# A change to a kernel

A Trainium2 kernel in Tile. Each change is traced through the code before it is run; then its result is given, and at the end why.

## The inputs

From the reference program:

~~~python
D_MODEL = 1024
BATCH = 1
SEQ = 256
DEPTH = 1
N_MEM = 256
EPS = 1e-6
MLSTM_HEADS = 4
MLSTM_HEAD_DIM = D_MODEL // MLSTM_HEADS
MLSTM_DIM = MLSTM_HEADS * MLSTM_HEAD_DIM
MLSTM_CHUNK = 128
CONV_WIDTH = 4
SGU_GROUPS = 8
SGU_GROUP_DIM = D_MODEL // SGU_GROUPS
SGU_DIM = SGU_GROUPS * SGU_GROUP_DIM
SGU_CHUNK = 128
N_BRANCH = 2
IN_WIDTHS = (2 * MLSTM_DIM, MLSTM_DIM, MLSTM_DIM, MLSTM_HEADS, MLSTM_HEADS, SGU_DIM, SGU_DIM, N_BRANCH * D_MODEL)
IN_DIM = sum(IN_WIDTHS)
SPLIT_POINTS = tuple(int(s) for s in np.cumsum(IN_WIDTHS)[:-1])
XATTN_HEADS = 4
XATTN_HEAD_DIM = D_MODEL // XATTN_HEADS
XATTN_DIM = XATTN_HEADS * XATTN_HEAD_DIM
MOE_GROUPS = 4
EXPERTS_PER_GROUP = 8
N_EXPERTS = MOE_GROUPS * EXPERTS_PER_GROUP
MOE_TOPK = 2
EXPERT_FF = D_MODEL // 2
MOE_BLOCK = 128
GRID_W = 64
CTX_LEN = 256
D_HYENA = 512
HYENA_ORDER = 2
FILTER_EMB = 33
FILTER_WIDTH = 64
FILTER_TARGET = 1e-2
FAST_DECAY_PCT = 0.3
SLOW_DECAY_PCT = 1.5
N_HEADS = 4
HEAD_DIM = 64
def setup_inputs(seed=0):
    out = dict(first_inputs(seed))
    for name, value in second_inputs(seed + 1).items():
        if name != "x":
            out[name + "_2"] = value
    return out
def setup_inputs(seed=0):
    import zlib
    import numpy as np
    out = dict(_drawn_inputs(seed))
    spreads = {}
    factors = {'norm_mix_g': 3.42,
     'b_gate': 8.0,
     'conv_b': 48.899,
     'mh_norm_g': 4.691,
     'sgu_norm_g': 5.064,
     'b_s': 4.104,
     'norm_x_g': 7.07,
     'norm_mem_g': 8.0,
     'b_rg': 64.0,
     'b_re': 37.744,
     'norm_f_g': 8.532,
     'b_ada_2': 3.325,
     'g_mix_post_2': 34.407,
     'g_ffn_pre_2': 2.725,
     'g_ffn_post_2': 36.074,
     'hy_conv_b_2': 28.69,
     'hy_f_b1_2': 18.183,
     'hy_f_b2_2': 19.125,
     'hy_f_b3_2': 4.639,
     'hy_f_freq_2': 25.343,
     'lambda_q1_2': 3.177,
     'lambda_k1_2': 170.824,
     'att_subln_g_2': 39.624,
     'norm_moe_g': 8.0,
     'w_rg': 3.051,
     'w_re': 3.004,
     'w1': 2.82,
     'g_mix_pre_2': 2.772,
     'hy_f_w1_2': 3.161,
     'hy_f_w2_2': 2.89,
     'hy_f_w3_2': 3.025,
     'lambda_q2_2': 8.0,
     'lambda_k2_2': 64.0}
    for name, (base, spread) in spreads.items():
        noise = np.random.default_rng([zlib.crc32(name.encode()), seed]).standard_normal(out[name].shape)
        drawn = base * np.exp(spread * noise) if base else spread * noise
        out[name] = __import__('jax').numpy.asarray(drawn.astype(out[name].dtype))
    for name, factor in factors.items():
        out[name] = (out[name] * factor).astype(out[name].dtype)
    return out
~~~

## The kernel

This version passes the check below. Parts that the changes do not touch are left out, as marked.

~~~python
import math
from contextlib import ExitStack
import numpy as np
import concourse.bass as bass
import concourse.tile as tile
from concourse import mybir
F32 = mybir.dt.float32
F32R = mybir.dt.float32r
BF16 = mybir.dt.bfloat16
I32 = mybir.dt.int32
AF = mybir.ActivationFunctionType
OP = mybir.AluOpType
AX = mybir.AxisListType
PSUM = bass.MemoryType.PSUM
P = 128
D = 1024
# ... lines 17 to 25 left out
WIDE = ("x", "mem", "w_in", "w_out", "w_xq", "w_xkv", "w_xo", "w1", "w3", "w2", "mh_norm_g", "sgu_norm_g", "b_gate", "b_if",
# ... lines 27 to 30 left out
def layout(inp):
# ... lines 32 to 36 left out
    g["l_wif"] = blocks(a["w_in"][0][:, 4096:4104])
    g["l_wr"] = blocks(np.concatenate([a["w_rg"][0], a["w_re"][0]], 1))
    g["l_br"] = np.concatenate([a["b_rg"][0], a["b_re"][0]])[None]
    g["l_wsT"] = a["w_s"][0].transpose(2, 0, 1)
# ... lines 41 to 79 left out
def body(nc, tc, I, out, dbg=None):
    with ExitStack() as ctx:
        _body(nc, tc, I, out, ctx, dbg or {})
def _body(nc, tc, I, out, ctx, dbg):
    V, A, G, T = nc.vector, nc.scalar, nc.gpsimd, nc.tensor
# ... lines 85 to 87 left out
    wk = ctx.enter_context(tc.tile_pool(name="wk", bufs=1))
    ps = ctx.enter_context(tc.tile_pool(name="ps", bufs=1, space=PSUM))
    def pool(name, side=None):
        kw = {"side": side} if side else {}
        return tc.tile_pool(name=name, bufs=1, reuse_waits="tile", **kw)
# ... lines 93 to 123 left out
    def wloads(wsrc, c0, n, KB=8):
        return [wload(wsrc[kb * P:(kb + min(4, KB - kb)) * P, c0:c0 + n], min(4, KB - kb), n) for kb in range(0, KB, 4)]
    def bcast(pl, src, n, off=0, eng=None, name=None, **kw):
        t = pl.tile([P, n], F32, name=name or "bc", **kw)
        (eng or nc.gpsimd).dma_start(t, bass.AP(tensor=src.tensor, offset=src.offset + off, ap=[[0, P], [1, n]]))
        return t
# ... lines 130 to 135 left out
    G.memset(nhalf, -0.5)
    w_in = I["w_in"][0]
    w_qk0 = [wtile(4, 512), wtile(4, 512)]
    def w_qk(k):
        return w_qk0[k // 4][:, k % 4:k % 4 + 2, :], w_in[k * P:(k + 2) * P, 0:512].rearrange("(k p) n -> p k n", p=P)
# ... lines 141 to 145 left out
    A.activation(wk.tile([P, 8], F32, name="warm", tag="rs8", bufs=4), nhalf, AF.Copy)
# ... lines 147 to 152 left out
    x = cst.tile([P, 2, D], F32, name="x")
# ... lines 154 to 159 left out
    bif = bcast(cst, I["b_if"], 8, name="bif")
    after, pend, last = [], [], {}
    def rsq(ss, k, mul, name="rs", pl=None):
# ... lines 163 to 166 left out
        G.tensor_scalar(r, ss, mul, EPS, op0=OP.mult, op1=OP.add)
        last["pool"] = G.tensor_tensor(r, r, nhalf[:, :k], op=OP.pow)
        return r
    def junk():
        return wk.tile([P, D], BF16, name="junk", tag="junk", bufs=1)
# ... lines 172 to 176 left out
    def hilo(hi, lo, src, sc=1.0):
        A.activation(hi, src, AF.Copy, scale=sc)
        V.scalar_tensor_tensor(lo, src, sc, f(hi), op0=OP.mult, op1=OP.subtract)
    def lo_of(lo, hi, src, g_, b):
        tb = wk.tile([P, S], F32, name="tb", tag="tb", bufs=1)[:, :lo.shape[1]]
        V.tensor_scalar(tb, src, g_, b, op0=OP.mult, op1=OP.add)
        V.tensor_tensor(lo, tb, f(hi), op=OP.subtract)
    def rows_of(dst, gcol):
        for hf in range(2):
            p = smp("rbc")
            for k in range(4):
                T.matmul(p[:, k * P:(k + 1) * P], gcol[:, 4 * hf + k:4 * hf + k + 1].to_broadcast([P, P]), ident,
# ... lines 189 to 196 left out
    def tr_split(src, KB, gcol=None, sc=1.0, bcol=None, hl=None, name="t", g="A"):
        hi, lo = hl if hl else (xTt(name + "h", g), xTt(name + "l", g))
        for kk in range(0, KB, 2):
# ... lines 200 to 203 left out
            for j in range(2):
# ... lines 205 to 207 left out
                else:
                    last["hi"] = A.activation(hi[:, k, :], pv[:, j, :], AF.Identity, bias=bcol[:, k:k + 1], scale=gcol[:, k:k + 1])
                    lo_of(lo[:, k, :], hi[:, k, :], pv[:, j, :], gcol[:, k:k + 1], bcol[:, k:k + 1])
        return hi, lo
    def split(w, n, place=None):
# ... lines 213 to 217 left out
        with tc.issue_after(last["sq"].ins) if "sq" in last else ExitStack():
            last["act"] = A.activation(h[:, :n], w, AF.Copy)
        last["dve"] = V.tensor_tensor(l[:, :n], w, f(h[:, :n]), op=OP.subtract)
        return h, l
    def dense(xh, xl, KB, ws, n, consume, ahead=None, tail=0):
        accs = [acc(), acc()]
        def products(k, t, h, l):
            s = slice(t * P, (t + 1) * P)
            p = accs[t][:, :n]
            T.matmul(p, xh[:, k, s], h[:, :n], start=k == 0, stop=False)
            T.matmul(p, xh[:, k, s], l[:, :n], start=False, stop=False)
            T.matmul(p, xl[:, k, s], h[:, :n], start=False, stop=k == KB - 1)
        held = []
        for k in range(KB):
            if ahead:
                ahead(k)
            held.append((k, split(ws[k // 4][:, k % 4, :], n)))
            if pend:
                pend.pop(0)()
            if k < KB - tail:
                for t in range(2):
                    products(k, t, *held[-1][1])
                held.pop()
            if k % 4 == 3 and after:
                after.pop(0)()
        for t in range(2):
            for k, hl in held:
                products(k, t, *hl)
            consume(t, accs[t][:, :n])
    def dense_T(xh, xl, KB, ws, n, consume, ahead=None):
        nb = n // P
        accs = [acc().rearrange("p (b s) -> p b s", b=2) for _ in range(0, nb, 2)]
        for k in range(KB):
            if ahead:
                ahead(k)
            h, l = split(ws[k // 4][:, k % 4, :], n)
            if pend:
                pend.pop(0)()
            for b in range(nb):
                s = slice(b * P, (b + 1) * P)
                p = accs[b // 2][:, b % 2, :]
                T.matmul(p, h[:, s], xh[:, k, :], start=k == 0 and b % 2 == 0, stop=False)
                T.matmul(p, h[:, s], xl[:, k, :], start=False, stop=False)
                T.matmul(p, l[:, s], xh[:, k, :], start=False, stop=k == KB - 1 and b in (nb - 1, b // 2 * 2 + 1))
            if k % 4 == 3 and after:
                after.pop(0)()
        for i, p in enumerate(accs):
            consume(i, p[:, :min(2, nb - 2 * i), :])
    def dense_tm(xh, xl, chunks, places, done=None):
        sp, i_ = [], 0
        for ws, n, _ in chunks:
            sp.append([])
            for k in range(8):
                sp[-1].append(split(ws[k // 4][:, k % 4, :], n, places[i_]))
                i_ += 1
        for t in range(2):
            s = slice(t * P, (t + 1) * P)
            for (ws, n, consume), hl in zip(chunks, sp):
                p = acc()[:, :n]
                for k, (h, l) in enumerate(hl):
                    T.matmul(p, xh[:, k, s], h[:, :n], start=k == 0, stop=False)
                    T.matmul(p, xh[:, k, s], l[:, :n], start=False, stop=False)
                    T.matmul(p, xl[:, k, s], h[:, :n], start=False, stop=k == 7)
                    if k % 4 == 3 and after:
                        after.pop(0)()
# ... lines 283 to 286 left out
        def place():
            return [pl.tile([P, 512], F32R, name=nm, tag=nm, bufs=bufs) for nm in ("sh", "sl")]
        return [place] * n
    def tr_t(src, t, hi, lo, gcol, bcol):
        s = slice(t * P, (t + 1) * P)
        for kk in (0, 4):
            p = tpp()
            for j in range(4):
                T.transpose(p[:, j * P:(j + 1) * P], src[:, (kk + j) * P:(kk + j + 1) * P], ident)
            for j in range(4):
                k = kk + j
                pj = p[:, j * P:(j + 1) * P]
                A.activation(hi[:, k, s], pj, AF.Identity, bias=bcol[:, k:k + 1], scale=gcol[:, k:k + 1])
                lo_of(lo[:, k, s], hi[:, k, s], pj, gcol[:, k:k + 1], bcol[:, k:k + 1])
    def copy_to(dst, **kw):
        def c(t, p):
            A.activation(dst[:, t, :], p, AF.Copy, **{k: v[:, t:t + 1] for k, v in kw.items()})
        return c
    mx = mixctx.enter_context(pool("mx"))
    def big(name, shape=(P, 2, D)):
        return mx.tile(list(shape), F32, name=name, tag="big", bufs=6)
    xh, xl = xTt("xmh", "A"), xTt("xml", "A")
    def x_hilo(k):
        hilo(xh[:, k, :], xl[:, k, :], xT0[:, k, :], col["norm_mix_g"][:, k:k + 1])
    for k in range(2):
        x_hilo(k)
    cbm = mx.tile([P, I["c_b"].shape[1]], F32, name="cbm")
    nc.sync.dma_start(cbm, I["c_b"])
    triu, maskT, maskN, sel127, nident = (cbm[:, k * P:(k + 1) * P] for k in range(5))
    rx = rsq(sumsq(x), 2, 1.0 / D, name="rx", pl=mx)
    rxh = mx.tile([P, 2], F32, name="rxh")
    V.tensor_scalar(rxh, rx, 0.5, None, op0=OP.mult)
    adac = cst.tile([P, 48, 2], F32, name="adac")
    mods = cst.tile([P, 7, 8], F32, name="mods")
    bada = col["b_ada_2"]
    def cond(pl, names):
        t = pl.tile([P, len(names), D], F32, name="cb")
        for i_, nm in enumerate(names):
            nc.gpsimd.dma_start(t[:, i_, :], bass.AP(tensor=I[nm].tensor, offset=I[nm].offset, ap=[[0, P], [1, D]]))
        return t
    def ada_steps(cb, n0, n1, k, tile_, ahead):
        w = {}
        ns = list(range(n0, n1, k))
        def load(i_):
            if i_ < len(ns):
                w[i_] = tile_()
                nc.gpsimd.dma_start(w[i_], I["l_waT"][ns[i_] * P:(ns[i_] + k) * P, :].rearrange("(k p) n -> p k n", p=P))
        def first():
            with tc.issue_after(last["act"].ins):
                A.activation(cb, cb, AF.Silu)
            with tc.issue_after(last["pool"].ins):
                for i_ in range(ahead):
                    load(i_)
        def step(i_):
            for b in range(k):
                n = ns[i_] + b
                for r_ in range(cb.shape[1]):
                    with tc.issue_after(last["dve"].ins):
                        V.scalar_tensor_tensor(junk(), w[i_][:, b, :], 1.0, cb[:, r_, :], op0=OP.mult, op1=OP.mult,
                                               accum_out=adac[:, n, r_:r_ + 1])
            load(i_ + ahead)
        return [first] + [lambda i_=i_: step(i_) for i_ in range(len(ns))]
    def make_mods():
        for r_ in range(2):
            V.tensor_tensor(adac[:, 0:16, r_], adac[:, 0:16, r_], bada[:, 0:16], op=OP.add)
            V.scalar_tensor_tensor(mods[:, r_, :], adac[:, 8:16, r_], 1.0, col["g_mix_pre_2"], op0=OP.add, op1=OP.mult)
            V.tensor_copy(mods[:, 5 + r_, :], adac[:, 0:8, r_])
    def make_mods2():
        V.tensor_tensor(adac[:, 16:40, 0], adac[:, 16:40, 0], bada[:, 16:40], op=OP.add)
        V.scalar_tensor_tensor(mods[:, 2, :], adac[:, 32:40, 0], 1.0, col["g_ffn_pre_2"], op0=OP.add, op1=OP.mult)
        V.tensor_tensor(mods[:, 3, :], adac[:, 16:24, 0], col["g_mix_post_2"], op=OP.mult)
    def make_mods3():
        V.tensor_tensor(adac[:, 40:48, 0], adac[:, 40:48, 0], bada[:, 40:48], op=OP.add)
        V.tensor_tensor(mods[:, 4, :], adac[:, 40:48, 0], col["g_ffn_post_2"], op=OP.mult)
    def none():
        pass
    with tc.issue_after(last["pool"].ins):
        cb = cond(mx, ("c_2", "c_ctx_2"))
    steps = ada_steps(cb, 0, 16, 1, lambda: wk.tile([P, 1, D], F32, name="waT", tag="xTB", bufs=2), 2)
    ada = [steps[0]] + [none] * 2
# ... lines 367 to 372 stand in the diff
        p = smp("row")
        for t in range(2):
            T.matmul(p[:, t * P:(t + 1) * P], src[:, t:t + 1].to_broadcast([P, P]), ident, start=True, stop=True)
        V.tensor_copy(dst, p[:, :S])
    def qk_chunk(ch):
        def c_qk(i_, p):
            if (ch, i_) == (0, 0):
                row_of(rxr, rx)
            qn = mx.tile([P, 2, S], F32, name="qn", tag="qn", bufs=2)
            def first():
                V.tensor_tensor(qn, p, rxr[:, None, :].to_broadcast([P, 2, S]), op=OP.mult)
            def conv(j):
                blk = ch * 4 + 2 * i_ + j
                pv = qn[:, j, :]
                y = mx.tile([P, S], F32, name="cy", tag="cy", bufs=3)
                A.activation(y, pv, AF.Identity, bias=cbc[:, blk:blk + 1], scale=cwc[:, 48 + blk:49 + blk])
                for tap_ in (2, 1, 0):
                    sh = 3 - tap_
                    V.scalar_tensor_tensor(y[:, sh:], pv[:, :S - sh], cwc[:, 16 * tap_ + blk:16 * tap_ + blk + 1],
                                           y[:, sh:], op0=OP.mult, op1=OP.add)
                A.activation((qT if blk < 8 else kT)[:, blk % 8, :], y, AF.Silu)
# ... lines 394 to 399 stand in the diff
    V.tensor_tensor(whl[:, :, 8:16], wif, f(whl[:, :, 0:8]), op=OP.subtract)
    def gate_logits():
        pz = smp("pz")
        for k in range(8):
            T.matmul(pz[0:16, :S], whl[:, k, :], xh[:, k, :], start=k == 0, stop=False)
            T.matmul(pz[0:8, :S], whl[:, k, 0:8], xl[:, k, :], start=False, stop=k == 7)
        zT = mx.tile([16, S], F32, name="zT")
        V.tensor_copy(zT, pz[0:16, :S])
        p = tpp()
        for t in range(2):
            T.transpose(p[:, 16 * t:16 * t + 16], zT[:, t * P:(t + 1) * P], ident[0:16, 0:16])
        pv = p[:, 0:32].rearrange("p (t n) -> p t n", t=2)
        zl = mx.tile([P, 2, 8], F32, name="zl")
        V.tensor_copy(zl, pv[:, :, 8:16])
        V.tensor_tensor(z, pv[:, :, 0:8], zl, op=OP.add)
        for t in range(2):
# ... lines 416 to 422 stand in the diff
    A.activation(sp, sp, AF.Exp, scale=-1.0)
    A.activation(sp, sp, AF.Ln, bias=1.0)
    lf = mx.tile([P, 2, 4], F32, name="lf")
    V.scalar_tensor_tensor(lf, zf, 0.0, sp, op0=OP.min, op1=OP.subtract)
    pb = smp("pb")
    T.matmul(pb[:, :8], triu, lf.rearrange("p c h -> p (c h)"), start=True, stop=True)
    b_ = mx.tile([P, 2, 4], F32, name="b_")
    V.tensor_copy(b_.rearrange("p c h -> p (c h)"), pb[:, :8])
    a_ = mx.tile([P, 2, 4], F32, name="a_")
    V.tensor_tensor(a_, zi, b_, op=OP.subtract)
    cm = mx.tile([P, 2, 4], F32, name="cm")
    for c in range(2):
        pa = smp("pa")
        for h in range(4):
            T.matmul(pa[:, h * P:(h + 1) * P], a_[:, c, h:h + 1].to_broadcast([P, P]), ident, start=True, stop=True)
        am = mx.tile([P, 4, P], F32, name="am", tag="am", bufs=1)
        V.tensor_tensor(am, pa.rearrange("p (h s) -> p h s", h=4), maskN[:, None, :].to_broadcast([P, 4, P]), op=OP.add)
        V.tensor_reduce(cm[:, c, :], am, AX.X, OP.max)
    M_ = mx.tile([P, 2, 4], F32, name="M_")
    mt = mx.tile([P, 2, 4], F32, name="mt")
    V.tensor_scalar(M_[:, 0, :], cm[:, 0, :], 0.0, None, op0=OP.max)
    V.tensor_tensor(mt[:, 0, :], b_[:, 0, :], M_[:, 0, :], op=OP.add)
    pl_ = smp("pl")
    T.matmul(pl_[:, 0:4], sel127, M_[:, 0, :], start=True, stop=True)
    T.matmul(pl_[:, 4:8], sel127, mt[:, 0, :], start=True, stop=True)
    ml = mx.tile([P, 2, 4], F32, name="ml")
    V.tensor_copy(ml.rearrange("p c h -> p (c h)"), pl_[:, :8])
    V.tensor_tensor(M_[:, 1, :], cm[:, 1, :], ml[:, 1, :], op=OP.max)
    V.tensor_tensor(mt[:, 1, :], b_[:, 1, :], M_[:, 1, :], op=OP.add)
    ex = mx.tile([P, 2, 4], F32, name="ex")
    V.tensor_tensor(ex[:, 0, :], a_[:, 0, :], ml[:, 0, :], op=OP.subtract)
    V.tensor_tensor(ex[:, 1, :], ml[:, 1, :], M_[:, 1, :], op=OP.subtract)
    A.activation(ex, ex, AF.Exp)
    em = mx.tile([P, 2, 4], F32, name="em")
    A.activation(em, mt, AF.Exp, scale=-1.0)
    ws, iw = ex[:, 0, :], ex[:, 1, :]
    DT = []
    for c in range(2):
        pm = smp("pm")
        for h in range(4):
            T.matmul(pm[:, h * P:(h + 1) * P], M_[:, c, h:h + 1].to_broadcast([P, P]), nident, start=True, stop=True)
        dt = mx.tile([P, 4, P], F32, name="dt%d" % c)
        V.tensor_tensor(dt, pm.rearrange("p (h s) -> p h s", h=4), maskT[:, None, :].to_broadcast([P, 4, P]), op=OP.add)
# ... lines 466 to 488 stand in the diff
        psd = smp("psd")
        s = slice(c * P, (c + 1) * P)
        for h in range(4):
            for db in range(2):
                T.matmul(psd[:, h * P:(h + 1) * P], kT[:, 2 * h + db, s], qT[:, 2 * h + db, s], start=db == 0, stop=db == 1)
        sd = mx.tile([P, 4, P], F32, name="sd%d" % c)
        V.scalar_tensor_tensor(sd, psd.rearrange("p (h s) -> p h s", h=4), 1.0 / 16, DT[c], op0=OP.mult, op1=OP.mult)
        SD.append(sd)
    for h in range(4):
        pk = tpp()
# ... lines 499 to 505 stand in the diff
            T.matmul(pc[:, :257], kw[:, db * P:(db + 1) * P], vv[:, 0, h, :], start=True, stop=True)
            A.activation(C[:, db, :], pc[:, :257], AF.Copy)
        pn = smp("pn0")
        T.matmul(pn[:, :257], SD[0][:, h, :], vv[:, 0, h, :], start=True, stop=True)
        A.activation(num[:, 0, h, :], pn[:, :257], AF.Copy)
        pi = smp("pi")
        for db in range(2):
            T.matmul(pi[:, :257], qT[:, 2 * h + db, P:S], C[:, db, :], start=db == 0, stop=db == 1)
        it = mx.tile([P, 257], F32, name="it", tag="it", bufs=1)
        A.activation(it, pi[:, :257], AF.Copy, scale=iw[:, h:h + 1])
        pn = smp("pn1")
        T.matmul(pn[:, :257], SD[1][:, h, :], vv[:, 1, h, :], start=True, stop=True)
        V.tensor_tensor(num[:, 1, h, :], pn[:, :257], it, op=OP.add)
    dd = mx.tile([P, 8], F32, name="dd")
    den = num[:, :, :, 256:257].rearrange("p c h o -> p (c h o)")
    V.scalar_tensor_tensor(dd, den, -1.0, den, op0=OP.mult, op1=OP.max)
    V.tensor_tensor(dd, dd, em.rearrange("p c h -> p (c h)"), op=OP.max)
    V.reciprocal(dd, dd)
    hs = mx.tile([P, 8], F32, name="hs")
    for c in range(2):
        for h in range(4):
# ... lines 527 to 533 stand in the diff
            def c_g(t, p, ch=ch, dst=dst):
                A.activation(dst[:, t, ch * 512:(ch + 1) * 512], p, AF.Gelu_apprx_tanh, scale=rx[:, t:t + 1])
            dense(xh, xl, 8, wloads(w_in, base + ch * 512, 512), 512, c_g)
        if dst is vn:
# ... lines 538 to 543 stand in the diff
                    q = 4 * c + h
                    V.scalar_tensor_tensor(ya[:, c, h * 256:(h + 1) * 256], num[:, c, h, :256], r2[:, q:q + 1],
                                           mhg[:, h * 256:(h + 1) * 256], op0=OP.mult, op1=OP.mult)
    for g in range(8):
        p = smp("pmix")
        gs = slice(g * P, (g + 1) * P)
        pv = p[:, :256].rearrange("p (c d) -> p c d", c=2)
        T.matmul(pv, wsT[:, g, :], vn[:, :, gs], start=True, stop=True)
        V.scalar_tensor_tensor(uu[:, :, gs], pv, col["b_s"][:, g:g + 1], uu[:, :, gs], op0=OP.add, op1=OP.mult)
    for ch in range(2):
        def c_o(t, p, ch=ch):
            th = mx.tile([P, 512], F32, name="tho", tag="tho", bufs=2)
            A.activation(th, p, AF.Tanh, scale=rxh[:, t:t + 1])
            y = ya[:, t, ch * 512:(ch + 1) * 512]
            V.scalar_tensor_tensor(y, th, 1.0, y, op0=OP.add, op1=OP.mult)
        dense(xh, xl, 8, wloads(w_in, 3072 + ch * 512, 512), 512, c_o)
    for br, dst in ((1, uu), (0, ya)):
        bg = bcast(mx, I["b_gate"], D, off=br * D, tag="gbc", bufs=2)
        for ch in range(2):
            def c_gt(t, p, ch=ch, dst=dst, bg=bg, br=br):
                s = slice(ch * 512, (ch + 1) * 512)
                th = mx.tile([P, 512], F32, name="tho", tag="tho", bufs=2)
                V.scalar_tensor_tensor(th, p, rx[:, t:t + 1], bg[:, s], op0=OP.mult, op1=OP.add)
                A.activation(th, th, AF.Tanh, scale=0.5)
                V.scalar_tensor_tensor(dst[:, t, s], th, 1.0, dst[:, t, s], op0=OP.add, op1=OP.mult)
                if br == 0:
                    V.scalar_tensor_tensor(ya[:, t, s], uu[:, t, s], 2.0, ya[:, t, s], op0=OP.mult, op1=OP.add)
            dense(xh, xl, 8, wloads(w_in, 6152 + br * D + ch * 512, 512), 512, c_gt)
    while after:
        after.pop(0)()
    yh, yl = tr_split(ya, 8, sc=0.25, name="y", g="B")
    mixctx.close()
    kvctx = ExitStack()
    pp2 = kvctx.enter_context(pool("pp2", "right"))
    kTc, vc = pp2.tile([P, 4, S], F32, name="kTc"), pp2.tile([P, 2, 512], F32, name="vc")
    wbctx = ExitStack()
    NB = 9
    wpB = wbctx.enter_context(tc.tile_pool(name="wpB", bufs=NB, side="right", reuse_waits="tile"))
    set_ring([wpA] * NA + [wpB] * NB)
    xactx = ExitStack()
    xa = xactx.enter_context(pool("xa"))
    def b8(name, shape=(P, 8, S)):
        return xa.tile(list(shape), F32, name=name, tag="b8", bufs=3)
    def add_x(ch):
        def c(t, p):
            xs = x[:, t, ch * 512:(ch + 1) * 512]
            V.tensor_tensor(xs, p, xs, op=OP.add)
        return c
    def to_T(dst, nat):
        for kk in (0, 2):
            V.tensor_copy(dst[:, kk:kk + 2, :], tr4(nat, kk))
    def xnat(name):
        return xa.tile([P, 2, 512], F32, name=name, tag="nat", bufs=1)
    later = {}
    for nm, chs in (("w_out", (0, 1)), ("w_xkv", (0,)), ("w_xq", (0, 1)), ("w_xkv", (1, 2, 3))):
        for ch in chs:
            later[nm, ch] = lambda nm=nm, ch=ch: wloads(I[nm][0], ch * 512, 512)
    order = [("w_out", 0), ("w_out", 1), ("w_xkv", 0), ("w_xq", 0), ("w_xq", 1), ("w_xkv", 1), ("w_xkv", 2), ("w_xkv", 3)]
    W = {k: later[k]() for k in order[:2]}
    memT, memn = b8("memT"), b8("memn", (P, 2, D))
    nc.sync.dma_start(memT, I["l_memT"].rearrange("p (k s) -> p k s", k=8))
    nc.sync.dma_start(memn, I["mem"][0].rearrange("(t p) d -> p t d", p=P))
    W.update({k: later[k]() for k in order[2:]})
    for ch in range(2):
        dense(yh, yl, 8, W["w_out", ch], 512, add_x(ch), tail=4 * ch)
    mh, ml_ = xTt("memh", "A"), xTt("meml", "A")
    with tc.issue_after(last["dve"].ins):
        for k in range(8):
            hilo(mh[:, k, :], ml_[:, k, :], memT[:, k, :], col["norm_mem_g"][:, k:k + 1])
    rm = rsq(sumsq(memn), 2, 1.0 / D, name="rm", pl=xa)
    kTx, vx, qTx = b8("kTx"), b8("vx", (P, 2, D)), b8("qTx")
    tap("x1", x)
    rx1 = rsq(sumsq(x), 2, 1.0 / D, name="rx1", pl=xa)
    sc1 = xa.tile([P, 2, 2], F32, name="sc1")
    for i_, c_ in enumerate((-1.0 / 16, 1.0 / 16)):
        G.tensor_scalar(sc1[:, i_, :], rx1, c_, None, op0=OP.mult)
    xh, xl = tr_split(x, 8, col["norm_x_g"], name="xx", g="B")
    def keys(ch):
        nat = xnat("knat")
        dense(mh, ml_, 8, W["w_xkv", ch], 512, copy_to(nat, scale=rm))
        to_T(kTx[:, 4 * ch:4 * ch + 4, :], nat)
    def queries(ch):
        def c_xq(i_, p):
            A.activation(qTx[:, 4 * ch + 2 * i_:4 * ch + 2 * i_ + 2, :], p, AF.Copy)
        dense_T(xh, xl, 8, W["w_xq", ch], 512, c_xq)
    def softmax(ch):
        for h in (2 * ch, 2 * ch + 1):
# ... lines 631 to 640 left out
            for t in range(2):
                pe = xa.tile([P, S], F32, name="pe", tag="pe", bufs=2)
                A.activation(pe, pv[:, t, :], AF.Exp, bias=mxx[:, 0, t:t + 1], scale=sc1[:, 1, t:t + 1],
# ... lines 644 to 657 left out
    wxo = [wloads(I["w_xo"][0], ch * 512, 512) for ch in range(2)]
    wck = [wloads(I["w_in_2"][0], 2048 + ch * 512, 512) for ch in range(2)]
    for ch in range(2, 4):
        dense(mh, ml_, 8, W["w_xkv", ch], 512, copy_to(vx[:, :, (ch - 2) * 512:(ch - 1) * 512], scale=rm))
# ... lines 662 to 669 left out
    cx = b8("cx", (P, 2, D))
    for t in range(2):
        nc.gpsimd.dma_start(cx[:, t, :], I["ctx_2"][0, t * P:(t + 1) * P, :])
    rc = rsq(sumsq(cx), 2, 1.0 / D)
# ... lines 674 to 676 left out
    for ch in range(2):
        dense(oh, ol, 8, wxo[ch], 512, add_x(ch))
# ... lines 679 to 684 left out
    brt = bcast(mo, I["l_br"], 36, name="brt")
# ... lines 686 to 694 left out
    for kk in range(0, 8, 2):
        pv = tr4(x, kk)
        A.activation(xmT[:, kk, :], pv[:, 0, :], AF.Copy, scale=g_moe[:, kk:kk + 1])
        V.tensor_scalar(xmT[:, kk + 1, :], pv[:, 1, :], g_moe[:, kk + 1:kk + 2], None, op0=OP.mult)
    rxm = rsq(sumsq(x), 2, 1.0 / D, name="rxm", pl=mo)
# ... lines 700 to 703 left out
    xnh, xnl = (xTt(n, "A", F32R, (P, 2, D)) for n in ("xnh", "xnl"))
    for t in range(2):
        A.activation(xnh[:, t, :], x[:, t, :], AF.Copy, scale=rxm[:, t:t + 1])
# ... lines 707 to 712 left out
    def first_max(src, dst, desc, shape, name):
# ... lines 714 to 716 left out
        return m, [
            lambda: V.tensor_reduce(m, src, AX.X, OP.max),
            lambda: V.tensor_tensor(dst, src, m[tuple(ax)].to_broadcast([P] + shape), op=OP.is_equal),
            lambda: V.tensor_tensor(dst, dst, desc, op=OP.mult),
            lambda: V.tensor_reduce(w, dst, AX.X, OP.max),
            lambda: V.tensor_tensor(dst, dst, w[tuple(ax)].to_broadcast([P] + shape), op=OP.is_equal)]
# ... lines 723 to 729 left out
    d8 = desc32[:, None, None, 0:8].to_broadcast([P, 2, 4, 8])
    gmx, s0 = first_max(gl, goh, desc4[:, None, :].to_broadcast([P, 2, 4]), [2, 4], "fg")
# ... lines 732 to 739 left out
    gb4 = goh[:, :, :, None].to_broadcast([P, 2, 4, 8])
    for k in range(2):
        V.tensor_tensor(E4[k], E4[k], gb4, op=OP.mult)
# ... lines 743 to 751 left out
    with tc.issue_after(chain.ins):
# ... lines 753 to 756 left out
    V.tensor_tensor(sl, pv, ebase[:, None, :].to_broadcast([P, 2, 32]), op=OP.add)
    V.tensor_scalar(far, pv, float(CAP), 1e6, op0=OP.is_ge, op1=OP.mult)
    V.tensor_tensor(sl, sl, far, op=OP.add)
# ... lines 760 to 762 left out
    V.tensor_tensor(tm, Ef, sl[:, None, :, :].to_broadcast([P, 2, 2, 32]), op=OP.mult)
    V.tensor_reduce(dest, tm, AX.X, OP.add)
    pre_ = mo.tile([P, 3, 32], F32, name="pre")
    def gather(iot, d1, d2, xg):
# ... lines 767 to 770 left out
        for k in range(8):
# ... lines 772 to 775 left out
            A.activation(xg[:, k, :], p[:, :256], AF.Copy, scale=g_moe[:, k:k + 1])
# ... lines 777 to 784 left out
    def ctx_k():
        def c_kc(i_, p):
            A.activation(kTc[:, 2 * i_:2 * i_ + 2, :], p, AF.Copy)
        dense_T(ch_, cl_, 8, wck[0], 512, c_kc)
    def ctx_v():
        dense(ch_, cl_, 8, wck[1], 512, copy_to(vc))
# ... lines 791 to 794 left out
    V.tensor_tensor(ge, gl, gmx[:, :, None].to_broadcast([P, 2, 4]), op=OP.subtract)
# ... lines 796 to 802 left out
        V.tensor_tensor(m, m, goh, op=OP.mult)
# ... lines 804 to 808 left out
    V.tensor_scalar(den2, ee, 1.0, None, op0=OP.add)
# ... lines 810 to 813 left out
    def bc_rows(dst, src):
        p = smp("prow")
        for k in range(2):
            for t in range(2):
                T.matmul(p[:, k * S + t * P:k * S + (t + 1) * P], src[:, k, t:t + 1].to_broadcast([P, P]), ident,
# ... lines 819 to 849 left out
    def overflow(n_over):
        with tc.If(n_over > 0):
# ... lines 852 to 861 left out
            V.tensor_tensor(lsf, ordn[0:1, None, :].to_broadcast([1, 8, 32]),
                            iota[0:1, 0:8, None].to_broadcast([1, 8, 32]), op=OP.is_equal)
            oe = op_.tile([1, 32], F32, name="oe")
            V.tensor_tensor(oe, ov[0:1, :], iota[0:1, 0:32], op=OP.mult)
            V.tensor_tensor(lsf, lsf, oe[:, None, :].to_broadcast([1, 8, 32]), op=OP.mult)
# ... lines 867 to 873 left out
            for k, e in enumerate(Ek):
                V.tensor_tensor(tm_, e, ordn[:, None, :].to_broadcast([P, 2, 32]), op=OP.mult)
# ... lines 876 to 886 left out
            with tc.For_i(0, n_over, 1):
# ... lines 888 to 903 left out
                for st in range(2):
# ... lines 905 to 909 left out
                    for q in range(2):
                        A.activation(ohT[q][:, :, st * P:(st + 1) * P],
                                     p[:, 2 * q * P:2 * (q + 1) * P].rearrange("p (q s) -> p q s", q=2), AF.Copy)
# ... lines 913 to 941 left out
    def filters():
# ... lines 943 to 973 left out
        def inverse():
            for ri in range(2):
# ... lines 976 to 979 left out
                A.activation(dft[:, 2 + ri], p.rearrange("p (b s) -> p b s", b=2), AF.Copy, scale=(1 - 2 * ri) / 256.0)
# ... lines 981 to 1005 left out
        def fH(n, ri):
            src = st["src"][ri]
            for fb_ in range(2):
# ... lines 1009 to 1011 left out
                if ri == 0:
                    for k in range(4):
                        T.matmul(p[:, k * P:(k + 1) * P], col["hy_bias_2"][:, 4 * n + k:4 * n + k + 1].to_broadcast([P, P]),
                                 ident, start=False, stop=k == 3)
                A.activation(Hf[:, n, ri, fb_, :], p, AF.Copy)
# ... lines 1017 to 1019 left out
    def wide_ring():
        late["fctx"].close()
        wc = late["wc"]
        late["nfg"] = wc.enter_context(pool("nfg", "right")).tile([P, D], F32, name="nfg")
# ... lines 1024 to 1026 left out
    def norm_part(t, hf, xs):
        if not (t or hf):
            late["xr"] = xTt("xr", "A", F32, (P, 2, D))
# ... lines 1030 to 1036 left out
        for i_, v in enumerate((x, late["xr"])):
            v, d = (v[:, 0, :], late["sq0"][:, i_:i_ + 1]) if t == 0 else (v[:, 1, s], late["sq"][:, i_, hf:hf + 1])
            last["sq"] = A.activation(junk()[:, :v.shape[1]], v, AF.Square, accum_out=d)
    hooks = {3: lambdas, 4: filters, 13: wide_ring}
    for j in range(NE // 2):
# ... lines 1042 to 1060 left out
        V.tensor_tensor(sg, sg, hp[1], op=OP.mult)
# ... lines 1062 to 1065 left out
        A.activation(hT, p.rearrange("p (q s) -> p q s", q=4), AF.Copy)
# ... lines 1067 to 1092 left out
    r2 = wk.tile([P, 2], F32, name="r2", tag="rs2", bufs=4)
    V.tensor_scalar(r2, s12[:, :, 0], EPS / D, EPS * EPS, op0=OP.mult, op1=OP.add)
    V.scalar_tensor_tensor(r2, s12[:, :, 1], 1.0 / D, r2, op0=OP.mult, op1=OP.add)
    r2pow = G.tensor_tensor(r2, r2, nhalf[:, :2], op=OP.pow)
    with tc.issue_after(r2pow.ins):
        r1 = rsq(s12[:, :, 0], 2, 1.0 / D)
    xs2 = xTt("xs2", "A", F32, (P, 2, D))
    for t in range(2):
        V.tensor_scalar(xs2[:, t, :], xr[:, t, :], r2[:, t:t + 1], None, op0=OP.mult)
    xh, xl = tr_split(xs2, 8, mods[:, 0, :], bcol=mods[:, 5, :], name="x2", g="B")
    with tc.issue_after(last["hi"].ins):
        for t in range(2):
            A.activation(x[:, t, :], xr[:, t, :], AF.Copy, scale=r1[:, t:t + 1])
# ... lines 1106 to 1113 left out
    steps = ada_steps(cb2, 16, 40, 1, lambda: hy.tile([P, 1, D], F32, name="waT", tag="waT", bufs=2), 2)
    after.extend(steps + [make_mods2])
    parts = hy.tile([P, 12, S], F32, name="parts", tag="parts", bufs=1)
    hcw, hcb = col["hy_conv_w_2"], col["hy_conv_b_2"]
    for ch in range(3):
        def c_h(i_, p, ch=ch):
            for j in range(2):
                b = ch * 4 + 2 * i_ + j
                pv, y = p[:, j, :], parts[:, b, :]
                A.activation(y, pv, AF.Identity, bias=hcb[:, b:b + 1], scale=hcw[:, 12 + b:13 + b])
                V.scalar_tensor_tensor(y[:, 1:], pv[:, :S - 1], hcw[:, b:b + 1], y[:, 1:], op0=OP.mult, op1=OP.add)
                V.scalar_tensor_tensor(y[:, :S - 1], pv[:, 1:], hcw[:, 24 + b:25 + b], y[:, :S - 1], op0=OP.mult, op1=OP.add)
        dense_T(xh, xl, 8, wloads(w_in2, ch * 512, 512), 512, c_h)
    z2h = z2l = None
    zt = parts[:, 0:4, :]
    for n in range(2):
        zn = u4("zn")
        for t in range(2):
# ... lines 1132 to 1134 left out
            A.activation(zn[:, t, :], p, AF.Copy)
# ... lines 1136 to 1168 left out
    for ch in range(2):
        nat = hy.tile([P, 2, 512], F32, name="qk2", tag="nat", bufs=2)
        dense(xh, xl, 8, wloads(w_in2, 1536 + ch * 512, 512), 512, copy_to(nat))
        rt = u4("rt")
        for t in range(2):
# ... lines 1174 to 1176 left out
            for x_ in range(2):
                V.tensor_tensor(r4[:, :, :, x_, :], q4[:, :, :, 1 - x_, :], s4[:, None, :, x_, :].to_broadcast([P, 8, 2, 16]), op=OP.mult)
            qv = nat[:, t, :].rearrange("p (h c) -> p h c", h=8)
            V.tensor_tensor(qv, qv, rope[:, 0, t, None, :].to_broadcast([P, 8, 64]), op=OP.mult)
            V.tensor_tensor(nat[:, t, :], nat[:, t, :], rt[:, t, :], op=OP.add)
        for kk in (0, 2):
            p = tr4(nat, kk)
            A.activation((qT2, kTn)[ch][:, kk:kk + 2, :], p, AF.Copy)
    aT6 = hy.tile([P, 6, 4, P], F32, name="aT6", tag="parts", bufs=1)
    aTs = [aT6[:, i_] for i_ in range(6)] + [hy.tile([P, 4, P], F32, name="aT%d" % i_) for i_ in range(2)]
    def softmaxes(t, h):
# ... lines 1188 to 1194 left out
        for i_ in range(2):
            V.tensor_reduce(st[:, i_, 0:1], ps_[i_], AX.X, OP.max)
            V.tensor_scalar(st[:, i_, 0:1], st[:, i_, 0:1], -0.125, None, op0=OP.mult)
            A.activation(pe[:, i_, :], ps_[i_], AF.Exp, bias=st[:, i_, 0:1], scale=0.125, accum_out=st[:, i_, 1:2])
# ... lines 1199 to 1205 left out
        A.activation(aTs[4 * t + h], p.rearrange("p (m s) -> p m s", m=4), AF.Copy)
    for t in range(2):
        for h in range(4):
            softmaxes(t, h)
        if after:
            after.pop(0)()
    dense(xh, xl, 8, wloads(w_in2, 2560, 512), 512, copy_to(vn2))
    gts = [xTt("gts%d" % br, "A", F32) for br in range(2)]
    def gate(br, ch):
        def c_g2(i_, p):
            A.activation(gts[br][:, 4 * ch + 2 * i_:4 * ch + 2 * i_ + 2, :], p, AF.Tanh, scale=0.5)
        dense_T(xh, xl, 8, wloads(w_in2, 3072 + br * D + ch * 512, 512), 512, c_g2)
# ... lines 1218 to 1221 left out
    for t in range(2):
# ... lines 1223 to 1228 left out
        for h in range(4):
            A.activation(junk()[:, :P], oo[:, t, h * P:(h + 1) * P], AF.Square, scale=2.0 ** -40,
# ... lines 1231 to 1235 left out
    V.tensor_tensor(r, r, om, op=OP.mult)
# ... lines 1237 to 1241 left out
    V.tensor_scalar(sub4, col["att_subln_g_2"].to_broadcast([P, 4]), 1.0 - 0.2, None, op0=OP.mult)
# ... lines 1243 to 1246 left out
    for br, (bh, bl, wn) in enumerate(((z2h, z2l, "w_hy_up_2"), (oh, ol, "w_att_up_2"))):
        for ch in range(2):
# ... lines 1249 to 1255 left out
            dense_T(bh, bl, 4, wloads(I[wn][0], ch * 512, 512, KB=4), 512, c_up2)
    while after:
        after.pop(0)()
# ... lines 1259 to 1264 left out
    def post(gcol):
        gb = tp2.tile([P, D], F32, name="gb", tag="bc", bufs=1)
        rows_of(gb, gcol)
        ys = [tp2.tile([P, D], F32, name="py", tag="py", bufs=2) for t in range(2)]
# ... lines 1269 to 1275 left out
        def add(t, n=D):
            s2 = wk.tile([P, 1], F32, name="s2", tag="ss", bufs=4)
            V.tensor_tensor(s2, ss[:, t, 0:1], ss[:, t, 1:2], op=OP.add)
            r = rsq(s2, 1, 1.0 / D)
            for s in (slice(c, c + n) for c in range(0, D, n)):
# ... lines 1281 to 1284 left out
    xh, xl = xTt("xfh", "A"), xTt("xfl", "A")
    def ffn_in(t):
# ... lines 1287 to 1289 left out
        r = rsq(ss, 1, 1.0 / D)
        V.tensor_scalar(ys[t], x[:, t, :], r, None, op0=OP.mult)
        tr_t(ys[t], t, xh, xl, mods[:, 2, :], adac[:, 24:32, 0])
    spctx = ExitStack()
    sp = spctx.enter_context(pool("sp"))
    dense_tm(mh2, ml2, [(wloads(I["w_out_2"][0], ch * 512, 512), 512, use(ch)) for ch in range(2)],
# ... lines 1296 to 1300 left out
    after += [none] * 3
    for st_ in ada_steps(cb3, 40, 48, 1, lambda: ff.tile([P, 1, D], F32, name="waT", tag="waT", bufs=1), 1):
        after += [st_, none]
    after.append(make_mods3)
# ... lines 1305 to 1307 left out
    for c0 in range(0, DFF, 512):
# ... lines 1309 to 1314 left out
        wg, wu = wloads(I["w_ffn_gate_2"][0], c0, n), wloads(I["w_ffn_up_2"][0], c0, n)
        if c0 == 0:
            dense_tm(xh, xl, [(wg, n, c_sg), (wu, n, c_up)], [None] * 4 + in_pool(ff, 10, 10) + [None] * 2)
# ... lines 1318 to 1329 left out
        dense_T(xh, xl, 8, wg, n, c_sgT)
        dense_T(xh, xl, 8, wu, n, c_upT)
    while after:
        after.pop(0)()
    use, add, ys = post(mods[:, 4, :])
    for ch in range(2):
        dense(fh, fl, NK, wloads(I["w_ffn_down_2"][0], ch * 512, 512, KB=NK), 512, use(ch), tail=4 * ch)
# ... lines 1337 to 1340 left out
_INS = ["x", "mem", "norm_mix_g", "w_in", "b_gate", "b_if", "conv_w", "conv_b", "mh_norm_g", "sgu_norm_g", "w_s", "b_s",
# ... lines 1342 to 1347 left out
def kernel(**inputs):
# ... lines 1349 to 1355 left out
    out = nc.dram_tensor("out_0_dram", (1, S, D), F32, kind="ExternalOutput").ap()
# ... lines 1357 to 1360 left out
~~~

## The check

Each version is built for the chip and then run in the instruction-level simulator with its race detector on. The run must end, and the outputs must be finite and agree with the reference within bounds. A version can fail by a data race, a semaphore race, a deadlock, NaN or inf, wrong values, a read of memory that it has not written, or a refusal by the build. The simulator fills memory that was never written with NaN and refuses most reads of bytes that still belong to an earlier tile. Tile gives a tile its slot at its first write; tiles of one tag take their slots in the order in which the code first writes them, while other ready work may be reordered; a deadlock over slots is found when the kernel is built. The race detector takes semaphore waits and drains, with what follows from them, as order. Queue order serves between TensorE's matmuls and transposes, except in the row-tile case below; on another engine it does not order a compute instruction's write after an earlier compute instruction's read, whatever the distance. It also counts as data races, when nothing orders them, two engines on one PSUM bank and 32-partition quadrant, reads included; two matmuls from different row tiles of one tiling mode into one bank and quadrant; and two Pool instructions in which different Q7 cores both read or both write the same 16 partitions, the cores being counted from each operand's start partition. A wait on an engine's compute instruction covers its earlier compute instructions. Most reads of SBUF or PSUM bytes last written under another tensor's name are refused, padding included.

## Change 1, to the kernel above

~~~diff
--- before.py
+++ after.py
@@ -367,6 +367,7 @@
     for i_ in range(1, 17, 2):
         ada += [steps[i_], steps[i_ + 1], none]
     ada.append(make_mods)
+    after += [none] * 5 + ada[:1] + ada[2:]
     cwc, cbc = col["conv_w"], col["conv_b"]
     rxr = mx.tile([P, S], F32, name="rxr")
     def row_of(dst, src):
@@ -394,6 +395,13 @@
             pend.extend([lambda: (first(), conv(0)), lambda: conv(1)])
         dense_T(xh, xl, 8, wloads(w_in, ch * 512, 512) if ch else w_qk0, 512, c_qk,
                 None if ch else lambda k: k < 6 and x_hilo(k + 2))
+    vv = big("vv", (P, 2, 4, 257))
+    G.memset(vv[:, :, :, 256:257], 1.0)
+    def v_chunk(ch):
+        def c_v(t, p):
+            A.activation(vv[:, t, 2 * ch:2 * ch + 2, 0:256], p.rearrange("p (h d) -> p h d", h=2), AF.Copy,
+                         scale=rx[:, t:t + 1])
+        dense(xh, xl, 8, wloads(w_in, 2048 + ch * 512, 512), 512, c_v)
     z = mx.tile([P, 2, 8], F32, name="z")
     whl = mx.tile([P, 8, 16], F32R, name="whl")
     A.activation(whl[:, :, 0:8], wif, AF.Copy)
@@ -416,7 +424,17 @@
             V.scalar_tensor_tensor(z[:, t, :], z[:, t, :], rx[:, t:t + 1], bif, op0=OP.mult, op1=OP.add)
     qT, kT = big("qT", (P, 8, S)), big("kT", (P, 8, S))
     qk_chunk(0)
+    qk_chunk(1)
+    wsT = mx.tile([P, 8, P], F32, name="wsT")
+    with tc.issue_after(last["pool"].ins):
+        mhg = bcast(mx, I["mh_norm_g"], D, tag="gbc", bufs=2)
+        sgg = bcast(mx, I["sgu_norm_g"], D, tag="gbc", bufs=2)
+        nc.gpsimd.dma_start(wsT, I["l_wsT"])
+        last["pool"] = G.tensor_tensor(wsT, wsT, triu[:, None, :].to_broadcast([P, 8, P]), op=OP.mult)
+    qk_chunk(2)
     gate_logits()
+    v_chunk(0)
+    qk_chunk(3)
     zi, zf = z[:, :, 0:4], z[:, :, 4:8]
     sp = mx.tile([P, 2, 4], F32, name="sp")
     V.scalar_tensor_tensor(sp, zf, -1.0, zf, op0=OP.mult, op1=OP.max)
@@ -466,23 +484,8 @@
         for h in range(4):
             A.activation(dt[:, h, :], dt[:, h, :], AF.Exp, bias=a_[:, c, h:h + 1])
         DT.append(dt)
-    qk_chunk(1)
-    wsT = mx.tile([P, 8, P], F32, name="wsT")
-    with tc.issue_after(last["pool"].ins):
-        mhg = bcast(mx, I["mh_norm_g"], D, tag="gbc", bufs=2)
-        sgg = bcast(mx, I["sgu_norm_g"], D, tag="gbc", bufs=2)
-        nc.gpsimd.dma_start(wsT, I["l_wsT"])
-        last["pool"] = G.tensor_tensor(wsT, wsT, triu[:, None, :].to_broadcast([P, 8, P]), op=OP.mult)
-    for ch in range(2, 4):
-        qk_chunk(ch)
-    after += ada
-    vv = big("vv", (P, 2, 4, 257))
-    G.memset(vv[:, :, :, 256:257], 1.0)
-    for ch in range(2):
-        def c_v(t, p, ch=ch):
-            A.activation(vv[:, t, 2 * ch:2 * ch + 2, 0:256], p.rearrange("p (h d) -> p h d", h=2), AF.Copy,
-                         scale=rx[:, t:t + 1])
-        dense(xh, xl, 8, wloads(w_in, 2048 + ch * 512, 512), 512, c_v)
+    V.tensor_scalar(ws, ws, 1.0 / 16, None, op0=OP.mult)
+    v_chunk(1)
     num = big("num", (P, 2, 4, 257))
     SD = []
     for c in range(2):
@@ -499,7 +502,7 @@
         for db in range(2):
             T.transpose(pk[:, db * P:(db + 1) * P], kT[:, 2 * h + db, 0:P], ident)
         kw = mx.tile([P, 256], F32, name="kw", tag="kw", bufs=2)
-        V.tensor_scalar(kw, pk[:, :256], ws[:, h:h + 1], 1.0 / 16, op0=OP.mult, op1=OP.mult)
+        A.activation(kw, pk[:, :256], AF.Copy, scale=ws[:, h:h + 1])
         C = mx.tile([P, 2, 257], F32, name="C", tag="C", bufs=2)
         for db in range(2):
             pc = smp("pc")
@@ -527,7 +530,6 @@
             q = 4 * c + h
             A.activation(junk()[:, :256], num[:, c, h, :256], AF.Square, scale=dd[:, q:q + 1], accum_out=hs[:, q:q + 1])
     r2 = rsq(hs, 8, 1.0 / 256)
-    V.tensor_tensor(r2, r2, dd, op=OP.mult)
     vn, uu = big("vn"), big("uu")
     for base, dst in ((5128, vn), (4104, uu)):
         for ch in range(2):
@@ -538,6 +540,7 @@
             r = rsq(sumsq(vn), 2, 1.0 / D)
             for t in range(2):
                 V.scalar_tensor_tensor(vn[:, t, :], vn[:, t, :], r[:, t:t + 1], sgg, op0=OP.mult, op1=OP.mult)
+            V.tensor_tensor(r2, r2, dd, op=OP.mult)
             ya = big("ya")
             for c in range(2):
                 for h in range(4):
~~~

### Trace

1. The diff, in order.
   - `after += [none] * 5 + ada[:1] + ada[2:]` fills the hook list before `qk_chunk(0)`, and the later `after += ada` goes. Buffers: `cb`, `waT` (tag `xTB`, 2 slots), `junk`, `adac`.
   - `vv` (tag `big`, 6 slots) and its memset move before `qT`/`kT`, and `v_chunk` becomes a function.
   - The call order becomes chunk 0, chunk 1, `wsT` block, chunk 2, `gate_logits`, v 0, chunk 3, gate arithmetic, v 1.
   - `ws` is scaled in place by 1/16. `kw` moves from VectorE to ScalarE, scaled by `ws` alone.
   - `r2 *= dd` moves behind the `vn` normalisation.

2. Hook count. `ada` is 1 + 2 + 8*3 + 1 = 28 entries. Dropping `ada[1]` leaves 27, and with five `none` the list is 32. Each `dense` or `dense_T` with KB=8 pops at k=3 and k=7. The pops are: q/k chunks 8, v 4, the `vn`/`uu` chunks 8, the `tho` chunks 4 and the gate chunks 8, total 32. `make_mods` is index 31, the last pop of the last gate chunk. Does a step survive into the next phase, where `cb` in `mx` is closed? No: the list is empty there, and `while after` would run any remainder before `mixctx.close()`.

3. Hook positions. Indices 0 to 3 fall in chunks 0 and 1, and 4 in chunk 2 at k=3. Index 5 (`first`) falls in chunk 2 at k=7, and 6 is `none`. Index 7 is the first step, in v 0 at k=7. A middle trip, i=7, sits at 7+3*3=16. The last steps sit at 28 and 29. `first` needs `last["act"]` (set by any split) and `last["pool"]`, which is the `wsT` multiply issued before chunk 2. Both exist. Each step also needs `last["dve"]`, set by every split. All sixteen `adac` columns 0 to 15 are written before `make_mods` reads them.

4. `waT` slots. `first` loads w[0] and w[1]; step i reads w[i] for both rows of `cb`, then loads w[i+2]. With two slots, load 2 waits for the VectorE reads of w[0], which were traced earlier. Could `xT0` occupy tag `xTB`? Its allocation is left out, but its last read is `x_hilo(7)` at k=5 of chunk 0, three chunks before the first load can come up. Those reads wait for nothing in the hooks, so no cycle forms. The next printed users of `xTB`, `yh` and `yl`, come after the drain.

5. `big` order. First writes are now `vv` (memset), `qT` (conv in chunk 1), `kT` (conv of chunk 2, popped in v 0), `num`, `vn`, `uu`, `ya`. Six slots hold the first six. `ya` needs one release from `vv`, `qT` or `kT`. Their readers are the `psd`, `pk`, `pc`, `pn` and `pi` products, all traced before `vn` is made and none needing `ya`. That wait is satisfiable. Slot size is the maximum, 2*4*257*4 = 8224 bytes, as before, and no new tag appears.

6. Who writes `vv`? The memset fills column 256 of each head. `v_chunk(0)` writes heads 0 and 1, `v_chunk(1)` heads 2 and 3, columns 0 to 255. `p.rearrange` gives [128,2,256], matching `vv[:, t, 2*ch:2*ch+2, 0:256]`. The readers `vv[:, c, h, :]` stand after `v_chunk(1)`, so all 257 columns are written. `rx` exists. The memset is on Pool with start partition 0 like its neighbours, so each core keeps its own partitions.

7. The `pend` list. Each q/k chunk leaves four entries. Chunk 0's run in chunk 1 at k=0..3, chunk 1's in chunk 2, chunk 2's in v 0, and chunk 3's in v 1. `gate_logits` pops none. Is `kT` complete before `psd`? Chunk 3's conv calls are popped at k=0..3 of `v_chunk(1)`, ahead of the `psd` loop, so blocks 12 to 15 are in place.

8. Do chunk 3's accumulators stay unread too long? `first()` reads `p` during v 1, with the gate arithmetic between. That arithmetic takes `smp` tiles, while v 1 takes two `acc()` tiles. The reads wait on chunk 3's products and `rxr`, never on v 1's products, so a slot wait by v 1 resolves. The `acc` pool depth is left out, but at any depth of two or more this argument stands. The `qn` tiles pair off the same way: two per chunk, first written in code order.

9. `gate_logits` after chunk 2. It reads `whl`, `wif`-derived data, and `xh`, `xl` for k=0..7, the last written in chunk 0 at k=5. It writes `z`; the reader `zi, zf` comes after v 0 and chunk 3. Every read is of written bytes.

10. Weight loads. `wloads` is called once per chunk except chunk 0, right before use, and eight-block chunks number the same as before. The ring therefore meets `set_ring` at the same total count, with each pair of tiles consumed in request order.

11. The `wsT` block. It still follows `qk_chunk(1)`, with DMA then in-place Pool multiply by `triu`, from `cbm` loaded long before. `gbc` takes `mhg`, `sgg`, then `bg`, whose slot waits on the `vn` and `ya` multiplies traced earlier. Nothing turns round.

12. `ws` scaling. `ws` is `ex[:, 0, :]`, [128,4] fp32, written by the Exp in place. The new multiply touches only half 0; `iw` is half 1. The only reader of `ws` is the `kw` line, so the 1/16 is applied exactly once: before, pk*ws/16; now, pk*(ws/16), and 1/16 is a power of two. The local `ws` parameters of `dense` do not collide.

13. `kw` on ScalarE. The Trainium skill's ScalarE page allows a per-partition pointer scale and a PSUM source, and the output is fp32 in SBUF. VectorE writes `ws` and ScalarE reads it; the tracked dependency supplies a semaphore. `pk`'s release now waits for ScalarE. `kw` has two slots, released by the `pc` products. Copy with a column scale is legal in the same form as `c_v`.

14. `r2`. It is [128,8] from `rsq(hs, 8, ...)`. The call in between is `rsq(..., 2, ...)`, bound to `r`, so `r2` keeps its name. The visible tags `rs8` and `rs2` have four slots each, and `rsq`'s own tile line is left out. Even on a shared tag, one further request does not use up four slots. `dd` remains unchanged after its last use as a Square scale. The product runs once, inside `if dst is vn`, before the `ya` multiplies read it.

15. Weighing. The counts, slot orders and factors all close. The riskiest new access is `waT` loading and its `cb` use while q/k chunks still run; it is closed by `first` landing at pop 5 with `last["pool"]` and `last["act"]` set, and by step i's reads traced before load i+2. The early `vv` slot closes because `ya` waits only on earlier products. The unseen part is the scheduler's handling of the changed ordering, where no cycle shows. The forecast is that the version passes.

Verdict before the run: it passes the check (chance of passing: 90 in 100).

### Result

The version passed the check.

## Why change 1 passed

A near version read memory that it had not written, or went out of bounds:

~~~text
RuntimeError: Attempt to read data for sbuf tensor kT_125 (id: 32) accessed memory that's uninitialized
~~~

From that version to this one:

~~~diff
--- before.py
+++ after.py
@@ -425,6 +425,15 @@
     qT, kT = big("qT", (P, 8, S)), big("kT", (P, 8, S))
     qk_chunk(0)
+    qk_chunk(1)
+    wsT = mx.tile([P, 8, P], F32, name="wsT")
+    with tc.issue_after(last["pool"].ins):
+        mhg = bcast(mx, I["mh_norm_g"], D, tag="gbc", bufs=2)
+        sgg = bcast(mx, I["sgu_norm_g"], D, tag="gbc", bufs=2)
+        nc.gpsimd.dma_start(wsT, I["l_wsT"])
+        last["pool"] = G.tensor_tensor(wsT, wsT, triu[:, None, :].to_broadcast([P, 8, P]), op=OP.mult)
+    qk_chunk(2)
     gate_logits()
     v_chunk(0)
+    qk_chunk(3)
     zi, zf = z[:, :, 0:4], z[:, :, 4:8]
     sp = mx.tile([P, 2, 4], F32, name="sp")
@@ -476,14 +485,6 @@
             A.activation(dt[:, h, :], dt[:, h, :], AF.Exp, bias=a_[:, c, h:h + 1])
         DT.append(dt)
-    qk_chunk(1)
-    wsT = mx.tile([P, 8, P], F32, name="wsT")
-    with tc.issue_after(last["pool"].ins):
-        mhg = bcast(mx, I["mh_norm_g"], D, tag="gbc", bufs=2)
-        sgg = bcast(mx, I["sgu_norm_g"], D, tag="gbc", bufs=2)
-        nc.gpsimd.dma_start(wsT, I["l_wsT"])
-        last["pool"] = G.tensor_tensor(wsT, wsT, triu[:, None, :].to_broadcast([P, 8, P]), op=OP.mult)
-    qk_chunk(2)
+    V.tensor_scalar(ws, ws, 1.0 / 16, None, op0=OP.mult)
     v_chunk(1)
-    qk_chunk(3)
     num = big("num", (P, 2, 4, 257))
     SD = []
@@ -502,5 +503,5 @@
             T.transpose(pk[:, db * P:(db + 1) * P], kT[:, 2 * h + db, 0:P], ident)
         kw = mx.tile([P, 256], F32, name="kw", tag="kw", bufs=2)
-        V.tensor_scalar(kw, pk[:, :256], ws[:, h:h + 1], 1.0 / 16, op0=OP.mult, op1=OP.mult)
+        A.activation(kw, pk[:, :256], AF.Copy, scale=ws[:, h:h + 1])
         C = mx.tile([P, 2, 257], F32, name="C", tag="C", bufs=2)
         for db in range(2):
@@ -530,5 +531,4 @@
             A.activation(junk()[:, :256], num[:, c, h, :256], AF.Square, scale=dd[:, q:q + 1], accum_out=hs[:, q:q + 1])
     r2 = rsq(hs, 8, 1.0 / 256)
-    V.tensor_tensor(r2, r2, dd, op=OP.mult)
     vn, uu = big("vn"), big("uu")
     for base, dst in ((5128, vn), (4104, uu)):
@@ -541,4 +541,5 @@
             for t in range(2):
                 V.scalar_tensor_tensor(vn[:, t, :], vn[:, t, :], r[:, t:t + 1], sgg, op0=OP.mult, op1=OP.mult)
+            V.tensor_tensor(r2, r2, dd, op=OP.mult)
             ya = big("ya")
             for c in range(2):
~~~

`qk_chunk` does not write `qT` or `kT` itself. `c_qk` only puts closures into `pend`, four per chunk, and each k of a later `dense` or `dense_T` pops one. So a chunk's four blocks exist only after four k steps of a later product have been traced. This rule comes from the code.

Chunk 3 holds blk 12 to 15, which are `kT` blocks 4 to 7. The `psd` products read them for h = 2 and 3 as `kT[:, 2 * h + db, s]`. In this version `qk_chunk(3)` stands before `v_chunk(1)`, whose k = 0..3 pop all four closures before the `psd` loop. Chunk 2's four were popped in `v_chunk(0)`.

The near version called `qk_chunk(3)` after `v_chunk(1)`, with no `dense` before `num` and the `psd` loop. The four closures stayed in `pend` until the first `vn` product, so `kT` blocks 4 to 7 were unwritten when read. The message names `kT_125` as uninitialized; the reading instruction is likely the `psd` matmul for h = 2, since the message does not name it.

The new `ws` scale also holds: `ws` has one reader, `kw`, and 1/16 is applied once.

On a chip. No chip run of this version is shown, and a pass in the simulator leaves that open.

The trace in hindsight. The forecast was right. Step 7 decided it: "popped at k=0..3 of `v_chunk(1)`, ahead of the `psd` loop" is exactly what the near version lacked. Step 15 nevertheless ranked `waT` as the riskiest access.

Step 4 is false in "three chunks before the first load": from chunk 0 to `first` in chunk 2 is two chunks.

Step 5 is false in "`num`, `vn`, `uu`, `ya`" and "`ya` needs one release". `ya` is written inside `if dst is vn`, before the `uu` products, so `ya` takes the sixth slot and `uu` is the seventh that needs a release. The early readers it listed still cover that. Step 15 repeats the slip in "`ya` waits only on earlier products": the tile that waits is `uu`.

Steps 4, 8, 10 and 14 rested partly on left-out lines (`xT0`, `acc`, the ring, `rsq`); the pass settles these for the checker.

To carry over. When calls whose writes are deferred into a list are reordered, count the entries and confirm that enough popping calls stand between the last push and the first read of the written tile.
